# A change to a kernel

A Trainium2 kernel in Tile. Each change is traced through the code before it is run; then its result is given, and at the end why.

## The inputs

From the reference program:

~~~python
D_MODEL = 1024
BATCH = 1
SEQ = 512
DEPTH = 2
N_MIXERS = 2
N_MLA_LAYERS = (DEPTH + 1) // 2
N_SGU_LAYERS = DEPTH // 2
MLA_HEADS = 8
QK_NOPE_DIM = 128
QK_ROPE_DIM = 64
QK_HEAD_DIM = QK_NOPE_DIM + QK_ROPE_DIM
V_HEAD_DIM = 128
Q_LORA_RANK = 256
KV_LORA_RANK = 128
ROPE_THETA = 10000.0
Q_BLOCK = 128
SGU_CHUNK = 128
SGU_WIDTH = 2 * D_MODEL
SGU_GROUPS = 8
SGU_GROUP_DIM = SGU_WIDTH // SGU_GROUPS
FFN_HIDDEN = 4 * D_MODEL
NORM_EPS = 1e-6
LN_EPS = 1e-5
kernel_name = "hybrid_mla_chunked_sgu_trunk"
_first_inputs = setup_inputs
_narrow_inputs = setup_inputs
~~~

The reference program's inputs, by name, type and shape:

~~~text
x: float32 [1, 512, 1024]
positions: int32 [1, 512]
norm_mix: float32 [2, 1024]
norm_ffn: float32 [2, 1024]
final_norm: float32 [1024]
mla_w_dkv: float32 [1, 1024, 448]
mla_q_norm: float32 [1, 256]
mla_kv_norm: float32 [1, 128]
mla_w_uq: float32 [1, 256, 1536]
mla_w_ukv: float32 [1, 128, 2048]
mla_w_o: float32 [1, 1024, 1024]
sgu_w_in: float32 [1, 1024, 4096]
sgu_ln_g: float32 [1, 2048]
sgu_ln_b: float32 [1, 2048]
sgu_w_spatial: float32 [1, 8, 128, 128]
sgu_b_spatial: float32 [1, 8, 128]
sgu_w_out: float32 [1, 2048, 1024]
ffn_w_up: float32 [2, 1024, 4096]
ffn_w_down: float32 [2, 4096, 1024]
~~~

## The kernel

This version passes the check below. Parts that the changes do not touch are left out, as marked.

~~~python
import math
from contextlib import ExitStack, contextmanager
from fractions import Fraction
import concourse.bass as bass
import concourse.tile as tile
from concourse import mybir
from concourse._compat import with_exitstack
from concourse.masks import make_identity
F32 = mybir.dt.float32
F32R = mybir.dt.float32r
I32 = mybir.dt.int32
AF = mybir.ActivationFunctionType
ALU = mybir.AluOpType
PSUM = bass.MemoryType.PSUM
P = 128
T = 512
NT = T // P
D = 1024
KD = D // P
NH = 8
RQ = 256
RKV = 128
SGW = 2048
EPS = 1e-6
# ... lines 25 to 32 left out
VECS = (
    ("norm_mix", 16), ("norm_ffn", 16), ("mla_q_norm", 2), ("mla_kv_norm", 1),
    ("sgu_ln_g", 16), ("sgu_ln_b", 16),
)
def _two_pi_pieces():
    x = 2 * Fraction("3.14159265358979323846264338327950288419716939937510582097494459")
    out = []
    for _ in range(5):
        q = Fraction(2) ** (math.floor(math.log2(float(x))) - 11)
        c = (x // q) * q
        out.append(float(c))
        x -= c
    return out
@with_exitstack
def trunk(ctx: ExitStack, tc: tile.TileContext, a):
    nc = tc.nc
# ... lines 49 to 55 stand in the diff
    def nm(s):
        count[0] += 1
# ... lines 58 to 65 stand in the diff
        kw = {} if bufs is None else {"bufs": bufs}
# ... lines 67 to 77 stand in the diff
        nc.scalar.copy(hl[0], src)
        low(eng or nc.vector, hl[1], src, hl[0])
        return hl
    edge = [None, None]
    def split_scaled(hl, src, g, square=None):
        h, l = hl
        edge[0] = nc.scalar.activation(h, src, AF.Copy, scale=g)
        if square is not None:
            nc.scalar.activation(square, src, AF.Square)
        edge[1] = nc.vector.scalar_tensor_tensor(
            out=l, in0=src, scalar=g, in1=h.bitcast(F32), op0=ALU.mult, op1=ALU.subtract
        )
        return hl
    @contextmanager
    def behind(ins):
        with tc.issue_after(ins[0].ins), tc.issue_after(ins[1].ins):
            yield
# ... lines 95 to 101 stand in the diff
        return w[r0 : r0 + rows, c0 : c0 + cols].rearrange("(k p) c -> p k c", p=P)
    @contextmanager
    def in_order():
        traced = nc.cur_bb.bb.instructions
        first = traced[-1] if len(traced) else None
        yield
        traced = list(nc.cur_bb.bb.instructions)
        at = 0 if first is None else next(
            k for k in reversed(range(len(traced))) if traced[k] is first
        ) + 1
        before = {}
# ... lines 113 to 128 left out
    ident = pers.tile([P, P], F32, name="ident")
    make_identity(nc, ident)
    ones = pers.tile([P, P], F32, name="ones")
    nc.vector.memset(ones, 1.0)
    ones_r = pers.tile([P, P], F32R, name="ones_r")
    nc.scalar.copy(ones_r, ones)
    mhalf = pers.tile([P, NT], F32, name="mhalf")
# ... lines 136 to 142 stand in the diff
    aab = pers.tile([P, NT, 32], F32, name="aab")
    G = pers.tile([P, nrow], F32, name="G")
    def gcol(key, k):
        return G[:, off[key] + k : off[key] + k + 1]
    def tok_sums(sq):
        st = psum()
        for i in range(NT):
            nc.tensor.matmul(
                st[:, i : i + 1], lhsT=sq[:, i * P : (i + 1) * P], rhs=ones[:, 0:1],
                start=True, stop=True,
            )
        return st[:, 0:NT]
    def inv_sqrt(v):
        r = small()
        nc.gpsimd.tensor_tensor(out=r, in0=v, in1=mhalf, op=ALU.pow)
        return r
    def diagonals(r):
        dg = tmp((P, NT, P))
        nc.vector.tensor_tensor(
            out=dg, in0=ident.unsqueeze(1).broadcast_to([P, NT, P]),
            in1=r.unsqueeze(2).broadcast_to([P, NT, P]), op=ALU.mult,
        )
        return dg.rearrange("p i q -> p (i q)")
    def row_form(dg, parts=False):
        ps = psum()
        if not parts:
            nc.tensor.matmul(ps, lhsT=ones, rhs=dg, start=True, stop=True)
        else:
# ... lines 171 to 208 stand in the diff
    gx = [None] * KD
    dkv = [None, None]
    cuts = (0, 1, 2, 4, 6, 8)
# ... lines 212 to 217 stand in the diff
    mask = latents.tile([P, T], F32, name="mask")
    with tc.tile_pool(name="start", bufs=1) as stp:
        rows = stp.tile([nrow, P], F32, name="rows")
        nc.sync.dma_start(rows, a["vecs"])
# ... lines 222 to 233 stand in the diff
            if c == 0:
                nc.sync.dma_start(posi, a["positions"].rearrange("b (i p) -> (b i) p", p=P))
                nc.sync.dma_start(invf, a["inv_freq"].partition_broadcast(P))
        posf = stp.tile([NT, P], F32, name="posf")
        def angles():
            def stile(s):
                return stp.tile([P, NT, 32], F32, tag="ang", name=nm(s), bufs=6)
            nc.gpsimd.tensor_tensor(
                out=ang, in0=pos.unsqueeze(2).broadcast_to([P, NT, 32]),
                in1=invf.unsqueeze(1).broadcast_to([P, NT, 32]), op=ALU.mult,
# ... lines 244 to 246 left out
            def rounded(q, step):
                k = stile("k")
                if step == 1.0:
                    ts(out=k, in0=q, scalar1=MAGIC, scalar2=None, op0=ALU.add)
                    ts(out=k, in0=k, scalar1=MAGIC, scalar2=None, op0=ALU.subtract)
                else:
                    ts(out=k, in0=q, scalar1=1.0 / step, scalar2=MAGIC, op0=ALU.mult, op1=ALU.add)
                    ts(out=k, in0=k, scalar1=MAGIC, scalar2=step, op0=ALU.subtract, op1=ALU.mult)
                return k
            q = stile("q")
            ts(out=q, in0=ang, scalar1=0.5 / math.pi, scalar2=None, op0=ALU.mult)
# ... lines 258 to 262 left out
            yield
            parts = []
# ... lines 265 to 267 left out
            ):
                part = stp.tile([P, NT, 32], F32, tag="part", name=nm("part"), bufs=13)
                nc.scalar.activation(part, k, AF.Copy, scale=C[c])
                parts.append(part)
            yield
            for part in parts:
                nc.gpsimd.tensor_sub(ang, ang, part)
            yield
            ts = nc.vector.tensor_scalar
            ts(out=q, in0=ang, scalar1=0.5 / math.pi, scalar2=None, op0=ALU.mult)
            yield
            k = stile("k")
            ts(out=k, in0=q, scalar1=MAGIC, scalar2=None, op0=ALU.add)
            yield
            ts(out=k, in0=k, scalar1=MAGIC, scalar2=None, op0=ALU.subtract)
            for c in range(3):
                yield
                nc.vector.scalar_tensor_tensor(
                    out=ang, in0=k, scalar=-C[c], in1=ang, op0=ALU.mult, op1=ALU.add
                )
            yield
            ts(out=ang, in0=ang, scalar1=3.1415925, scalar2=-3.1415925, op0=ALU.min, op1=ALU.max)
            yield
            nc.vector.scalar_tensor_tensor(
                out=aab, in0=ang, scalar=-1.0, in1=ang, op0=ALU.mult, op1=ALU.max
            )
# ... lines 294 to 310 stand in the diff
                dkv[b] = wtiles(4, 448)
            h, l = dkv[b]
            s = slice(k0, k0 + cuts[c + 1] - cuts[c])
            split((h[:, s, :], l[:, s, :]), draw[c])
        def dkv_mm(m, k, terms=None):
            if lat[m] is None:
                lat[m] = psum()
            h, l = dkv[k // 4]
            cs = slice(col[m], col[m] + P)
            mm3(
                lat[m], (h[:, k % 4, cs], l[:, k % 4, cs]), gx[k], k == 0, k == KD - 1,
                terms or (0, 1, 2),
            )
        sums = stp.tile([P, NC, NT], F32, name="sums")
        def x_squares(c):
            n = cuts[c + 1] - cuts[c]
# ... lines 327 to 333 stand in the diff
            for m in range(4):
                dkv_mm(m, k, terms)
        warm = psum()
        for _ in range(WARM):
            nc.tensor.transpose(warm[:, 0:P], ident, ident)
        gps = psum()
        nc.tensor.transpose(gps[:, 0:nrow], rows, ident[0:nrow, 0:nrow])
        pos = stp.tile([P, NT], F32, name="pos")
        with in_order():
# ... lines 343 to 350 left out
            pps = psum()
            nc.tensor.transpose(pps[:, 0:NT], posf, ident[0:NT, 0:NT])
# ... lines 353 to 358 left out
            turn = angles()
            next(turn)
            mms(0, (1, 2))
            x_tr(2)
            x_tr(3)
# ... lines 364 to 379 stand in the diff
                x_squares(c)
            mms(2)
            x_tr(6)
            x_tr(7)
# ... lines 384 to 391 stand in the diff
            m = small()
            nc.vector.tensor_reduce(
                out=m, in_=sums.rearrange("p c i -> p i c"), axis=mybir.AxisListType.X, op=ALU.add
            )
            nc.vector.tensor_scalar(
                out=m, in0=m, scalar1=1.0 / D, scalar2=EPS, op0=ALU.mult, op1=ALU.add
            )
            nc.gpsimd.tensor_tensor(out=rx, in0=m, in1=mhalf, op=ALU.pow)
            for _ in turn:
                pass
    with tc.tile_pool(name="att", bufs=1) as att:
# ... lines 403 to 409 stand in the diff
        def chained(sq, n, scale):
            st = tok_sums(sq)
            m = small()
            nc.vector.tensor_tensor(out=m, in0=st, in1=rx2, op=ALU.mult)
            nc.vector.tensor_scalar(
                out=m, in0=m, scalar1=1.0 / n, scalar2=EPS, op0=ALU.mult, op1=ALU.add
            )
            r = inv_sqrt(m)
            def rest():
                r2 = small()
                nc.vector.scalar_tensor_tensor(
                    out=r2, in0=r, scalar=scale, in1=rx, op0=ALU.mult, op1=ALU.mult
                )
                return r2
            return rest
        def rope(eng, src, n, cs, sn, dst, new=tmp):
            s4 = src.rearrange("p n (e f) -> p n e f", e=2)
            A, B = new((P, n, 2, 32)), new((P, n, 2, 32))
            eng.tensor_tensor(
                out=A, in0=s4, in1=cs.unsqueeze(2).broadcast_to([P, n, 2, 32]), op=ALU.mult
            )
            eng.tensor_tensor(
                out=B, in0=s4, in1=sn.unsqueeze(2).broadcast_to([P, n, 2, 32]), op=ALU.mult
            )
            eng.tensor_sub(dst[:, :, 0:32], A[:, :, 0, :], B[:, :, 1, :])
            eng.tensor_add(dst[:, :, 32:64], A[:, :, 1, :], B[:, :, 0, :])
        def stack():
            return att.tile([P, 4, 2, 64], F32R, tag="pt", name=nm("st"), bufs=10)
        qps = [None] * NT
        def q_rope_mm(i):
            qps[i] = psum()
            isl = slice(i * P, (i + 1) * P)
            for k in range(2):
                mm3(
                    qps[i], (cq[k][0][:, isl], cq[k][1][:, isl]),
# ... lines 445 to 449 left out
        def q_rope(i):
            if i < 2:
                eng, qs = nc.vector, qps[i].rearrange("p (h c) -> p h c", h=NH)
            else:
                eng, qs = nc.gpsimd, space[:, 0].rearrange("p (h c) -> p h c", h=NH)
# ... lines 455 to 465 left out
        def q_stack(i):
            qst[i] = []
            for hh in range(2):
                st = stack()
# ... lines 470 to 474 left out
        def q_rope_tr(i, hh):
# ... lines 476 to 481 left out
            for h4 in range(4):
                dst = qr[hh * 4 + h4][:, i * P : (i + 1) * P]
                src = ps[:, h4 * P : (h4 + 1) * P]
# ... lines 485 to 489 left out
        def query(h):
            ps = psum()
            cs = slice(h * P, (h + 1) * P)
# ... lines 493 to 499 left out
        def value_products(h, i2):
            ps = psum()
            for j in range(2):
                isl = slice((i2 * 2 + j) * P, (i2 * 2 + j + 1) * P)
# ... lines 504 to 507 left out
            return lambda: V.__setitem__((h // 2, i2), split(pair(gxp, "g"), ps))
# ... lines 509 to 512 left out
        def k_tile(shape=(P, NT, 64)):
            return att.tile(list(shape), F32, tag="kr", name=nm("kr"), bufs=4)
        def k_rope_tr():
            for v in range(2):
                ps = psum()
                for i in range(NT):
                    nc.tensor.transpose(
                        ps[:, i * P : (i + 1) * P],
                        krs[v][:, i].rearrange("p e f -> p (e f)").bitcast(F32), ident,
                    )
                t = att.tile([P, T], F32R, name=f"krT{v}")
                nc.scalar.copy(t, ps)
                krT2.append(t)
        with in_order():
            for k in range(4, KD):
                dkv_mm(2, k)
            sq_kv = tmp()
            nc.scalar.activation(sq_kv, lat[2], AF.Square)
            for k in range(4, KD):
                dkv_mm(0, k)
            sq_q = tmp()
            split_scaled(cq[0], lat[0], gcol("mla_q_norm", 0), sq_q)
            qrw = uq_part(128, 192)
            nc.scalar.activation(sin, ang, AF.Sin)
            nc.scalar.activation(cos, aab, AF.Sin, scale=-1.0, bias=halfpi)
            rx2 = small()
            nc.vector.tensor_mul(rx2, rx, rx)
            rkv = chained(sq_kv, RKV, 1.0)()
            dg = diagonals(rkv)
            for k in range(4, KD):
                dkv_mm(1, k)
            sq = tmp()
            split_scaled(cq[1], lat[1], gcol("mla_q_norm", 1), sq)
            nc.gpsimd.tensor_add(sq_q, sq_q, sq)
            qnw = uq_part(0, 128)
            for k in range(4, KD):
                dkv_mm(3, k)
# ... lines 550 to 567 stand in the diff
            kv_part(0, 2)
            q_rope_mm(0)
            q_rope(0)
            nrq = nrq_rest()
            rq = small()
            nc.gpsimd.tensor_scalar(
                out=rq, in0=nrq, scalar1=-1.0, scalar2=None, op0=ALU.mult
            )
            kps = psum()
            for i in range(NT):
                nc.tensor.transpose(kps[:, i * P : (i + 1) * P], krT[:, i * P : (i + 1) * P], ident)
# ... lines 579 to 581 left out
            nc.vector.tensor_tensor(
                out=kr, in0=kps.rearrange("p (i c) -> p i c", c=P)[:, :, 64:128],
                in1=rx.unsqueeze(2).broadcast_to([P, NT, 64]), op=ALU.mult,
# ... lines 585 to 589 left out
            krs = [stack() for _ in range(2)]
            for e in range(2):
                nc.scalar.copy(krs[0][:, :, e, :], kro)
            q_rope(1)
            for e in range(2):
                low(nc.vector, krs[1][:, :, e, :], kro, krs[0][:, :, 0, :])
# ... lines 596 to 612 left out
        def scores(h):
            sums, rs = small(), small()
# ... lines 615 to 621 left out
            for i in range(NT):
                n = (i + 1) * P
                isl = slice(i * P, (i + 1) * P)
# ... lines 625 to 633 left out
                nc.vector.tensor_tensor_reduce(
                    out=sm[:, 0:n], in0=s, in1=mask[:, T - n : T], scale=-1.0, scalar=-NEG,
                    op0=ALU.add, op1=ALU.min, accum_out=mx,
                )
                nc.gpsimd.tensor_mul(mx, mx, rq[:, i : i + 1])
                p = att.tile([P, n], F32, tag=f"p{i}", name=nm("p"), bufs=1)
                marks[0] = nc.scalar.activation(
                    p, sm[:, 0:n], AF.Exp, scale=nrq[:, i : i + 1], bias=mx,
                    accum_out=sums[:, i : i + 1],
# ... lines 643 to 650 left out
        def probs_tr(h):
            ps = [psum() for _ in range(3)]
            for i in range(NT):
                for j in range(i + 1):
                    b, c = place[j]
                    c += (i - j) * P
                    nc.tensor.transpose(
                        ps[b][:, c : c + P], pr[h, i][:, j * P : (j + 1) * P], ident
                    )
            out = []
            for b, w in ((0, 512), (1, 512), (2, 256)):
                hl = tuple(t[:, 0:w] for t in pair(att, "pt", 10))
                out.append(split(hl, ps[b][:, 0:w]))
            pt[h] = out
        O = {}
        def attend(h):
            ps = psum()
            for j in range(NT):
                vs = slice((j % 2) * 256 + (h % 2) * P, (j % 2) * 256 + (h % 2 + 1) * P)
                vv = V[h // 2, j // 2]
                b, c = place[j]
                ww = slice(c, c + (NT - j) * P)
                mm3(
                    ps[:, j * P : T], (vv[0][:, vs], vv[1][:, vs]),
                    (pt[h][b][0][:, ww], pt[h][b][1][:, ww]), j == 0, j == NT - 1,
                )
# ... lines 677 to 706 stand in the diff
                waiting.pop(0)()
        splits = []
        def sgo(n):
            for _ in range(min(n, len(splits))):
                splits.pop(0)()
# ... lines 712 to 715 left out
        with behind(marks):
# ... lines 717 to 720 left out
        with behind(marks):
            kv_part(4, NH)
        for h in range(NH):
            if h in (3, 5):
                parts, pieces = project(0, (h - 3) // 2, cut=2)
                splits += parts
                waiting += pieces
            probs_tr(h)
            first, second = (keys, query) if h in (1, 3) else (query, keys)
            if 1 <= h and h + 2 < NH:
                first(h + 2)
            if h + 1 < NH:
                scores(h + 1)
            if h + 2 < NH:
# ... lines 735 to 739 left out
            if h % 2 == 0 and h + 2 < NH:
                values(h + 2)
            pgo(h)
        go(8)
        for u in range(2):
# ... lines 745 to 819 stand in the diff
        v = sg.tile([P, NT, SGW], F32, name="v")
        st = sg.tile([P, NT, 4, 6], F32, name="st")
        mv = sg.tile([P, NT, 2], F32, name="mv")
        def staged(i):
            return v[:, 2 * i : 2 * i + 2, SGW - 512 :].rearrange("p a (b t) -> p a b t", t=P)
# ... lines 825 to 838 left out
        def mix_transposed(gg):
            ps = psum()
            for g4 in range(4):
                nc.tensor.transpose(ps[:, g4 * P : (g4 + 1) * P], wsp[:, gg, g4, :], ident)
            nc.scalar.copy(wt_half(gg), ps)
        def mix_shifts(gg):
            ps = psum()
            nc.tensor.matmul(ps, lhsT=ones, rhs=wt_half(gg), start=True, stop=True)
            for g4 in range(4):
                for e in range(2):
                    j = 2 * (gg * 4 + g4) + e
                    nc.vector.scalar_tensor_tensor(
                        out=Bt[:, j, :], in0=ps[:, g4 * P : (g4 + 1) * P],
                        scalar=gcol("sgu_ln_b", j), in1=bsp[:, gg, g4, :],
                        op0=ALU.mult, op1=ALU.add,
                    )
        for c in range(4):
            acc = [psum() for _ in range(NT)]
            for kk in range(2):
                wh, wl = unit(wview(w_in, kk * 512, 512, SGW + c * 512, 512), 4, 512)
                for i in range(NT):
                    isl = slice(i * P, (i + 1) * P)
                    for k4 in range(4):
                        k = kk * 4 + k4
                        mm3(
                            acc[i], (gx[k][0][:, isl], gx[k][1][:, isl]),
# ... lines 865 to 871 stand in the diff
                if kk == 0 and c == 2:
                    mix_shifts(0)
                    mix_shifts(1)
            for i in range(NT):
                vc = v[:, i, c * 512 : (c + 1) * 512]
                nc.scalar.activation(vc, acc[i], AF.Gelu, scale=r[:, i : i + 1])
                nc.vector.bn_stats(out=st[:, i, c, :], in_=vc)
            if c == 0:
                rb = row_form(dg, True)
        wu = None
        uu = {}
        def u_tile(j):
            nonlocal wu
            if j % 2 == 0:
                wu = unit(wview(w_in, 0, D, j * P, 256), KD, 256)
            ps = psum()
            cs = slice((j % 2) * P, (j % 2 + 1) * P)
            for k in range(KD):
                mm3(ps, (wu[0][:, k, cs], wu[1][:, k, cs]), gx[k], k == 0, k == KD - 1)
            t = tmp()
            nc.vector.tensor_tensor(out=t, in0=ps, in1=rb, op=ALU.mult)
            nc.scalar.activation(t, t, AF.Gelu)
            uu[j] = t
        def mixed_tile(j):
            ps = psum()
# ... lines 897 to 901 left out
            m = tmp((P, NT, P))
            nc.vector.scalar_tensor_tensor(
                out=m, in0=ps.rearrange("p (i t) -> p i t", t=P), scalar=gcol("sgu_ln_g", j),
                in1=Bt[:, j : j + 1, :].broadcast_to([P, NT, P]), op0=ALU.mult, op1=ALU.add,
            )
            m = m.rearrange("p i t -> p (i t)")
            nc.vector.tensor_mul(m, m, uu.pop(j))
# ... lines 909 to 924 stand in the diff
        var = small()
        nc.vector.tensor_scalar(out=var, in0=mv[:, :, 1], scalar1=LN_EPS, scalar2=None, op0=ALU.add)
        rstd = inv_sqrt(var)
        for i in range(NT):
            nc.vector.tensor_scalar(
                out=v[:, i, :], in0=v[:, i, :], scalar1=mv[:, i, 0:1], scalar2=rstd[:, i : i + 1],
                op0=ALU.subtract, op1=ALU.mult,
            )
        u_tile(1)
        waiting = []
        hid = []
        def go(n):
            for _ in range(min(n, len(waiting))):
                waiting.pop(0)()
        for j in range(16):
            go(2)
            hid.append(mixed_tile(j))
            go(2)
            if j + 2 < 16:
                u_tile(j + 2)
            if j % 2:
                assert not waiting
# ... lines 947 to 997 stand in the diff
                )
            def mean(i, e, rest):
                m = small(1)
                nc.vector.tensor_scalar(
                    out=m, in0=ssum[:, i, e : e + 1], scalar1=1.0 / D, scalar2=rest,
                    op0=ALU.mult, op1=ALU.add,
                )
                return m
            def inverse(m):
                r = small(1)
                nc.gpsimd.tensor_tensor(out=r, in0=m, in1=mhalf[:, 0:1], op=ALU.pow)
                return r
# ... lines 1010 to 1018 stand in the diff
                block(i, 512, 512, 1)
                finish(i)
            block(2, 0, 512, 0)
            block(2, 512, 512, 1)
            finish(2)
            i = NT - 1
            z = [tmp() for _ in range(2)]
            m = EPS
            for e, (c0, cols) in enumerate(((0, 512), (512, 256), (768, 256))):
# ... lines 1028 to 1034 stand in the diff
            nc.vector.tensor_scalar(out=z[1], in0=z[1], scalar1=r, scalar2=None, op0=ALU.mult)
# ... lines 1036 to 1042 stand in the diff
]
def kernel(**inputs):
    import numpy as np
    import concourse.bacc as bacc
    from concourse.bass_utils import run_bass_kernel_spmd
    nc = bacc.Bacc("TRN2", target_bir_lowering=False, num_devices=1)
    arrays = {n: np.ascontiguousarray(inputs[n]) for n in _INS}
    arrays["vecs"] = np.concatenate([np.asarray(inputs[n]).reshape(-1, P) for n, _ in VECS])
    arrays["inv_freq"] = (10000.0 ** (-np.arange(0, 64, 2) / 64)).astype(np.float32)
    aps = {}
    for n, v in arrays.items():
        aps[n] = nc.dram_tensor(f"in_{n}", v.shape, mybir.dt.from_np(v.dtype), kind="ExternalInput").ap()
    aps["out"] = nc.dram_tensor("out_0", (1, T, D), F32, kind="ExternalOutput").ap()
# ... lines 1056 to 1059 left out
~~~

## The check

Each version is built for the chip and then run in the instruction-level simulator with its race detector on. The run must end, and the outputs must be finite and agree with the reference within bounds. A version can fail by a data race, a semaphore race, a deadlock, NaN or inf, wrong values, a read of memory that it has not written, or a refusal by the build. The simulator fills memory that was never written with NaN and refuses most reads of bytes that still belong to an earlier tile. Tile gives a tile its slot at its first write; tiles of one tag take their slots in the order in which the code first writes them, while other ready work may be reordered; a deadlock over slots is found when the kernel is built.

## Change 1, to the kernel above

~~~diff
--- before.py
+++ after.py
@@ -49,7 +49,6 @@
     pers = ctx.enter_context(tc.tile_pool(name="pers", bufs=1))
     gxp = ctx.enter_context(tc.tile_pool(name="gxp", bufs=16))
     wp = ctx.enter_context(tc.tile_pool(name="wp", bufs=3))
-    tp = ctx.enter_context(tc.tile_pool(name="tp", bufs=7))
     sp = ctx.enter_context(tc.tile_pool(name="sp", bufs=12))
     psp = ctx.enter_context(tc.tile_pool(name="psp", bufs=8, space=PSUM))
     count = [0]
@@ -58,8 +57,20 @@
         return f"{s}_{count[0]}"
     def psum():
         return psp.tile([P, T], F32, tag="ps", name=nm("ps"))
-    def tmp(shape=(P, T)):
-        return tp.tile(list(shape), F32, tag="t", name=nm("t"))
+    scratch = []
+    raws = []
+    @contextmanager
+    def stage(n_raw, n):
+        with tc.tile_pool(name=nm("rp"), bufs=n_raw) as r, tc.tile_pool(name=nm("tp"), bufs=n) as p:
+            raws.append(r)
+            scratch.append(p)
+            yield
+            raws.pop()
+            scratch.pop()
+    def raw_tile(shape, name="wr"):
+        return raws[-1].tile(list(shape), F32, tag="wr", name=nm(name))
+    def tmp(shape=(P, T), tag="t", **kw):
+        return scratch[-1].tile(list(shape), F32, tag=tag, name=nm(tag), **kw)
     def small(n=NT):
         return sp.tile([P, n], F32, tag=f"s{n}", name=nm("s"))
     def pair(pool, tag, bufs=None, n=T):
@@ -67,11 +78,13 @@
         h = pool.tile([P, n], F32R, tag=tag, name=nm("h"), **kw)
         l = pool.tile([P, n], F32R, tag=tag, name=nm("l"), **kw)
         return h, l
-    def mm3(out, l, r, start, stop, terms=(0, 1, 2)):
+    def mm3(out, l, r, start, stop, terms=(0, 1, 2), **kw):
         (lh, ll), (rh, rl) = l, r
         for t in terms:
             lhsT, rhs = ((lh, rh), (lh, rl), (ll, rh))[t]
-            nc.tensor.matmul(out, lhsT=lhsT, rhs=rhs, start=start and t == 0, stop=stop and t == 2)
+            nc.tensor.matmul(
+                out, lhsT=lhsT, rhs=rhs, start=start and t == 0, stop=stop and t == 2, **kw
+            )
     def low(eng, l, src, h):
         return eng.tensor_sub(l, src, h.bitcast(F32))
     def split(hl, src, eng=None):
@@ -95,7 +108,7 @@
     def wtiles(n1, n2):
         return tuple(wp.tile([P, n1, n2], F32R, tag=t, name=nm(t)) for t in ("wh", "wl"))
     def unit(src, n1, n2):
-        raw = wp.tile([P, n1, n2], F32, tag="wr", name=nm("wr"), bufs=2)
+        raw = raw_tile((P, n1, n2), "wr")
         nc.sync.dma_start(raw, src)
         return split(wtiles(n1, n2), raw)
     def wview(w, r0, rows, c0, cols):
@@ -136,7 +149,7 @@
     nc.vector.memset(mhalf, -0.5)
     halfpi = pers.tile([P, 1], F32, name="halfpi")
     nc.vector.memset(halfpi, math.pi / 2)
-    x = [pers.tile([P, T], F32, name=f"x{k}") for k in range(KD)]
+    x = pers.tile([P, NT, D], F32, name="x")
     sin = pers.tile([P, NT, 32], F32, name="sin")
     cos = pers.tile([P, NT, 32], F32, name="cos")
     ang = pers.tile([P, NT, 32], F32, name="ang")
@@ -171,38 +184,32 @@
             h, l = dg
             nc.tensor.matmul(ps, lhsT=ones_r, rhs=h, start=True, stop=False)
             nc.tensor.matmul(ps, lhsT=ones_r, rhs=l, start=False, stop=True)
-        rb = tp.tile([P, T], F32, tag="rb", name=nm("rb"), bufs=1)
+        rb = tmp(tag="rb", bufs=1)
         nc.scalar.copy(rb, ps)
         return rb
     class Norm:
         def __init__(self):
-            self.acc = None
-        def add(self, k):
-            if self.acc is None:
-                self.acc = tp.tile([P, T], F32, tag="acc", name=nm("acc"), bufs=1)
-                nc.scalar.activation(self.acc, x[k], AF.Square)
-            else:
-                sq = tmp()
-                nc.scalar.activation(sq, x[k], AF.Square)
-                eng = nc.vector if k == KD - 1 else nc.gpsimd
-                eng.tensor_add(self.acc, self.acc, sq)
-        def rows(self, new):
-            h, l = split(new(), self.acc)
-            st = psum()
-            for i in range(NT):
-                isl = slice(i * P, (i + 1) * P)
-                for x_, start in ((h, True), (l, False)):
-                    nc.tensor.matmul(
-                        st[:, 2 * i : 2 * i + 2], lhsT=x_[:, isl], rhs=ones_r[:, 0:2],
-                        start=start, stop=not start,
-                    )
+            self.sums = sp.tile([P, NT, 2], F32, tag="ss", name=nm("ss"), bufs=2)
+        def add(self, i, u):
+            sq = tmp()
+            nc.scalar.activation(
+                sq, x[:, i, u * 512 : (u + 1) * 512], AF.Square,
+                accum_out=self.sums[:, i, u : u + 1],
+            )
+        def mean(self):
             m = small()
+            nc.vector.tensor_tensor(
+                out=m, in0=self.sums[:, :, 0], in1=self.sums[:, :, 1], op=ALU.add
+            )
             nc.vector.tensor_scalar(
-                out=m, in0=st[:, 0 : 2 * NT].rearrange("p (i e) -> p i e", e=2)[:, :, 0],
-                scalar1=1.0 / D, scalar2=EPS, op0=ALU.mult, op1=ALU.add,
-            )
-            r = inv_sqrt(m)
-            return r, split(new(), diagonals(r))
+                out=m, in0=m, scalar1=1.0 / D, scalar2=EPS, op0=ALU.mult, op1=ALU.add
+            )
+            return m
+    def features(k, g):
+        ps = psum()
+        for i in range(NT):
+            nc.tensor.transpose(ps[:, i * P : (i + 1) * P], x[:, i, k * P : (k + 1) * P], ident)
+        return split_scaled(pair(gxp, "g"), ps, g)
     wd = a["mla_w_dkv"][0]
     col = (0, 128, 256, 320)
     lat = [None] * 4
@@ -212,6 +219,7 @@
     NC = len(cuts) - 1
     rx = small()
     lp = ctx.enter_context(ExitStack())
+    lp.enter_context(stage(2, 7))
     latents = lp.enter_context(tc.tile_pool(name="latents", bufs=1))
     cq = [pair(latents, "c", 6) for _ in range(2)]
     ckv = pair(latents, "c", 6)
@@ -222,12 +230,11 @@
         posi = stp.tile([NT, P], I32, name="posi")
         invf = stp.tile([P, 32], F32, name="invf")
         xsrc = a["x"].rearrange("b (i p) d -> p (b i) d", p=P)
-        xin, draw = [], []
+        draw = []
         for c in range(NC):
             n = cuts[c + 1] - cuts[c]
-            t = stp.tile([P, NT, n * P], F32, name=f"xin{c}")
-            nc.sync.dma_start(t, xsrc[:, :, cuts[c] * P : cuts[c + 1] * P])
-            xin.append(t)
+            cs = slice(cuts[c] * P, cuts[c + 1] * P)
+            nc.sync.dma_start(x[:, :, cs], xsrc[:, :, cs])
             t = stp.tile([P, n, 448], F32, name=f"draw{c}")
             nc.sync.dma_start(t, wview(wd, cuts[c] * P, n * P, 0, 448))
             draw.append(t)
@@ -294,17 +301,14 @@
             yield
         xps = {}
         def x_tr(k):
-            c = max(c for c in range(NC) if cuts[c] <= k)
             xps[k] = psum()
             for i in range(NT):
                 nc.tensor.transpose(
                     xps[k][:, i * P : (i + 1) * P],
-                    xin[c][:, i, (k - cuts[c]) * P : (k - cuts[c] + 1) * P], ident,
+                    x[:, i, k * P : (k + 1) * P], ident,
                 )
         def x_split(k):
-            gx[k] = split_scaled(pair(gxp, "g"), xps[k], gcol("norm_mix", k))
-        def x_copy(k):
-            nc.scalar.copy(x[k], xps.pop(k))
+            gx[k] = split_scaled(pair(gxp, "g"), xps.pop(k), gcol("norm_mix", k))
         def dkv_split(c):
             b, k0 = cuts[c] // 4, cuts[c] % 4
             if k0 == 0:
@@ -327,7 +331,8 @@
             for i in range(NT):
                 junk = stp.tile([P, n * P], F32, tag=f"sq{n}", name=nm("sq"), bufs=2)
                 nc.vector.tensor_tensor_reduce(
-                    out=junk, in0=xin[c][:, i, :], in1=xin[c][:, i, :], scale=1.0, scalar=0.0,
+                    out=junk, in0=x[:, i, cuts[c] * P : cuts[c + 1] * P],
+                    in1=x[:, i, cuts[c] * P : cuts[c + 1] * P], scale=1.0, scalar=0.0,
                     op0=ALU.mult, op1=ALU.add, accum_out=sums[:, c, i : i + 1],
                 )
         def mms(k, terms=None):
@@ -364,16 +369,12 @@
             x_split(2)
             dkv_split(2)
             x_split(3)
-            x_copy(0)
-            x_copy(1)
             mms(1)
             x_tr(4)
             x_tr(5)
             x_split(4)
             dkv_split(3)
             x_split(5)
-            x_copy(2)
-            x_copy(3)
             next(turn)
             next(turn)
             for c in range(3):
@@ -384,8 +385,6 @@
             x_split(6)
             dkv_split(4)
             x_split(7)
-            for k in range(4, 8):
-                x_copy(k)
             mms(3)
             x_squares(3)
             x_squares(4)
@@ -403,7 +402,7 @@
         wuq = a["mla_w_uq"][0].rearrange("(k p) (h c) -> p k h c", p=P, h=NH)
         def uq_part(c0, c1):
             n = c1 - c0
-            raw = wp.tile([P, 2, NH, n], F32, tag="wr", name=nm("wq"), bufs=2)
+            raw = raw_tile((P, 2, NH, n), "wq")
             for k in range(2):
                 nc.sync.dma_start(raw[:, k], wuq[:, k, :, c0:c1])
             return split(wtiles(2, NH * n), raw.rearrange("p k h c -> p k (h c)"))
@@ -550,18 +549,18 @@
             rkv_b = row_form(dg)
             krT = tmp()
             nc.scalar.copy(krT, lat[3])
-            cn = tp.tile([P, T], F32, tag="acc", name="cn", bufs=1)
+            cn = tmp(tag="acc", bufs=1)
             nc.vector.scalar_tensor_tensor(
                 out=cn, in0=lat[2], scalar=gcol("mla_kv_norm", 0), in1=rkv_b,
                 op0=ALU.mult, op1=ALU.mult,
             )
             split(ckv, cn)
-            kvr = wp.tile([P, NH, 256], F32, tag="wr", name="kvr", bufs=2)
+            kvr = raw_tile((P, NH, 256), "kvr")
             nc.sync.dma_start(kvr, a["mla_w_ukv"][0].rearrange("p (h c) -> p h c", h=NH))
             kvw = wtiles(NH, 256)
             def kv_part(h0, h1):
                 split(tuple(t[:, h0:h1, :] for t in kvw), kvr[:, h0:h1, :])
-            space = wp.tile([P, 4, T], F32, tag="wr", name="space", bufs=2)
+            space = raw_tile((P, 4, T), "space")
             q_rope_mm(2)
             nrq_rest = chained(sq_q, RQ, -SCALE)
             q_rope(2)
@@ -677,30 +676,29 @@
             O[h] = split(pair(att, "qo", 13), ps)
         wo = a["mla_w_o"][0]
         def project(h0, u, after=None, cut=1):
-            raw = wp.tile([P, 4, 512], F32, tag="wr", name=nm("wr"), bufs=2)
+            raw = raw_tile((P, 4, 512), "wr")
             nc.sync.dma_start(raw, wview(wo, h0 * P, 512, u * 512, 512))
             wh, wl = wtiles(4, 512)
             def part(k):
                 with behind(marks):
                     split((wh[:, k : k + cut, :], wl[:, k : k + cut, :]), raw[:, k : k + cut, :])
-            def piece(d4):
-                d = u * 4 + d4
+            us = slice(u * 512, (u + 1) * 512)
+            def piece(i):
                 ps = psum()
-                cs = slice(d4 * P, (d4 + 1) * P)
+                isl = slice(i * P, (i + 1) * P)
                 for k in range(4):
-                    mm3(ps, (wh[:, k, cs], wl[:, k, cs]), O[h0 + k], k == 0, k == 3)
-                nc.vector.tensor_add(x[d], x[d], ps)
+                    oh, ol = O[h0 + k]
+                    mm3(ps, (oh[:, isl], ol[:, isl]), (wh[:, k, :], wl[:, k, :]), k == 0, k == 3)
+                nc.vector.tensor_add(x[:, i, us], x[:, i, us], ps)
                 if after is not None:
-                    after(d)
+                    after(i, u)
             return (
                 [lambda k=k: part(k) for k in range(0, 4, cut)],
-                [lambda d4=d4: piece(d4) for d4 in range(4)],
-            )
-        next_gx = [None] * KD
+                [lambda i=i: piece(i) for i in range(NT)],
+            )
         norm = Norm()
-        def after(d):
-            next_gx[d] = split_scaled(pair(gxp, "g"), x[d], gcol("norm_ffn", d))
-            norm.add(d)
+        def after(i, u):
+            norm.add(i, u)
         waiting = []
         def go(n):
             for _ in range(min(n, len(waiting))):
@@ -745,75 +743,122 @@
             parts, pieces = project(4, u, after, 4)
             for f in parts + pieces:
                 f()
+        gx0 = [features(k, gcol("norm_ffn", k)) for k in range(KD)]
     lp.close()
-    def ffn(layer, gx, norm, pool, nbuf, after, meanwhile=None, last=None):
+    def ffn(layer, gx, norm, pool, after=None, last=None):
         w_up, w_dn = a["ffn_w_up"][layer], a["ffn_w_down"][layer]
-        rb = None
-        waiting = []
-        hid = []
-        def square(ps):
-            t = tmp()
+        m = norm.mean()
+        r2 = small()
+        nc.vector.reciprocal(r2, m)
+        H = T // 2
+        def quarter():
+            return tuple(pool.tile([P, 4, H], F32R, tag="q", name=nm("q"), bufs=10) for _ in range(2))
+        def accumulate(i, u, ps):
+            xs = x[:, i, u * 512 : (u + 1) * 512]
             nc.vector.scalar_tensor_tensor(
-                out=t, in0=ps, scalar=0.0, in1=rb, op0=ALU.max, op1=ALU.mult
-            )
-            s = tmp()
-            nc.scalar.activation(s, t, AF.Square)
-            h, l = pair(pool, "hid", nbuf)
-            nc.scalar.activation(h, t, AF.Square)
-            low(nc.vector, l, s, h)
-            hid.append((h, l))
+                out=xs, in0=ps, scalar=r2[:, i : i + 1], in1=xs, op0=ALU.mult, op1=ALU.add
+            )
+        def raw_weights(src):
+            raw = raw_tile((P, 4, 512), "wr")
+            nc.sync.dma_start(raw, src)
+            return raw
+        def product(acc, l, r, first):
+            for b in range(2):
+                bs = slice(b * P, (b + 1) * P)
+                for k in range(4):
+                    mm3(
+                        acc[b], (l[0][:, k, bs], l[1][:, k, bs]), (r[0][:, k, :], r[1][:, k, :]),
+                        first and k == 0, k == 3, skip_group_check=True,
+                    )
         for c in range(4):
-            hid.clear()
+            s = pool.tile([P, 8, T], F32, tag="s", name=nm("s"))
+            a11, a12 = s[:, 0:4, 0:H], s[:, 4:8, 0:H]
+            a21, a22 = s[:, 0:4, H:T], s[:, 4:8, H:T]
             for u in range(4):
-                src = wview(w_up, 0, D, c * 1024 + u * 256, 256)
-                if c == 0 and u == 1:
-                    with behind(edge):
-                        wh, wl = unit(src, KD, 256)
-                else:
-                    wh, wl = unit(src, KD, 256)
+                wh, wl = unit(wview(w_up, 0, D, c * 1024 + u * 256, 256), KD, 256)
                 for f in range(2):
                     ps = psum()
                     cs = slice(f * P, (f + 1) * P)
                     for k in range(KD):
                         mm3(ps, (wh[:, k, cs], wl[:, k, cs]), gx[k], k == 0, k == KD - 1)
-                    waiting.append(ps)
-                    if c == u == 0:
-                        if f == 1:
-                            r, dg = norm.rows(lambda: pair(pool, "hid", nbuf))
-                        continue
-                    if rb is None:
-                        rb = row_form(dg, True)
-                    for ps in waiting:
-                        square(ps)
-                    waiting.clear()
-                if c == 3 and meanwhile is not None:
-                    meanwhile(u)
+                    t = tmp()
+                    nc.scalar.activation(t, ps, AF.Relu)
+                    nc.scalar.activation(s[:, u * 2 + f, :], t, AF.Square)
+                if u == 1:
+                    A11 = split(quarter(), a11)
+            A12 = split(quarter(), a12)
             if c == 3 and last is not None:
-                last(hid)
+                last(r2, accumulate, raw_weights, (A11, A12, split(quarter(), a21), split(quarter(), a22)))
                 break
-            for u in range(4):
-                wh, wl = unit(wview(w_dn, c * 1024, 1024, u * 256, 256), 8, 256)
-                for f in range(2):
-                    d = u * 2 + f
-                    ps = psum()
-                    cs = slice(f * P, (f + 1) * P)
-                    for k in range(8):
-                        mm3(ps, (wh[:, k, cs], wl[:, k, cs]), hid[k], k == 0, k == 7)
-                    nc.vector.tensor_add(x[d], x[d], ps)
-                    if c == 3:
-                        after(d)
-    gx0 = next_gx
-    next_gx1 = [None] * KD
+            def wq(kh, u):
+                return raw_weights(wview(w_dn, c * 1024 + kh * 512, 512, u * 512, 512))
+            sub = nc.vector.tensor_sub
+            b11, b21 = wq(0, 0), wq(1, 0)
+            A22 = split(quarter(), a22)
+            nc.vector.tensor_add(a22, a21, a22)
+            nc.vector.tensor_sub(a21, a11, a21)
+            nc.vector.tensor_sub(a11, a22, a11)
+            S2 = split(quarter(), a11)
+            X, Y = [psum() for _ in range(2)], [psum() for _ in range(2)]
+            B = split(wtiles(4, 512), b11)
+            product(X, A11, B, True)
+            for b in range(2):
+                accumulate(b, 0, X[b])
+            B = split(wtiles(4, 512), b21)
+            b12, b22 = wq(0, 1), wq(1, 1)
+            Z = [psum() for _ in range(2)]
+            product(Z, A12, B, True)
+            for b in range(2):
+                accumulate(b, 0, Z[b])
+                if c == 3:
+                    after(b, 0)
+            sub(b11, b12, b11)
+            t2 = raw_tile((P, 4, 512), "wr")
+            sub(t2, b22, b11)
+            B = split(wtiles(4, 512), t2)
+            product(X, S2, B, False)
+            for b in range(2):
+                accumulate(b, 1, X[b])
+            sub(b21, b21, t2)
+            sub(b12, b22, b12)
+            S3 = split(quarter(), a21)
+            B = split(wtiles(4, 512), b12)
+            product(X, S3, B, False)
+            for b in range(2):
+                accumulate(2 + b, 1, X[b])
+            B = split(wtiles(4, 512), b21)
+            product(X, A22, B, False)
+            for b in range(2):
+                accumulate(2 + b, 0, X[b])
+                if c == 3:
+                    after(2 + b, 0)
+            sub(a12, a12, a11)
+            S1 = split(quarter(), a22)
+            B = split(wtiles(4, 512), b11)
+            product(Y, S1, B, True)
+            for b in range(2):
+                accumulate(2 + b, 1, Y[b])
+                if c == 3:
+                    after(2 + b, 1)
+            S4 = split(quarter(), a12)
+            B = split(wtiles(4, 512), b22)
+            product(Y, S4, B, False)
+            for b in range(2):
+                accumulate(b, 1, Y[b])
+                if c == 3:
+                    after(b, 1)
     norm1 = Norm()
-    def after_mlp0(d):
-        next_gx1[d] = split_scaled(pair(gxp, "g"), x[d], gcol("norm_mix", KD + d))
-        norm1.add(d)
-    with tc.tile_pool(name="ffn0", bufs=1) as fp:
-        ffn(0, gx0, norm, fp, 30, after_mlp0)
-    gx = next_gx1
-    next_gx2 = [None] * KD
+    def after_mlp0(i, u):
+        norm1.add(i, u)
+        if (i, u) == (3, 0):
+            gx1.extend(features(k, gcol("norm_mix", KD + k)) for k in range(4))
+    gx1 = []
+    with stage(4, 4), tc.tile_pool(name="ffn0", bufs=1) as fp:
+        ffn(0, gx0, norm, fp, after_mlp0)
+        gx1.extend(features(k, gcol("norm_mix", KD + k)) for k in range(4, KD))
+    gx = gx1
     norm2 = Norm()
-    with tc.tile_pool(name="sgu", bufs=1) as sg:
+    with stage(2, 7), tc.tile_pool(name="sgu", bufs=1) as sg:
         w_in, w_out = a["sgu_w_in"][0], a["sgu_w_out"][0]
         wt = sg.tile([P, 8, P], F32, name="wt")
         Bt = sg.tile([P, 16, P], F32, name="Bt")
@@ -865,7 +910,8 @@
                             (wh[:, k4, :], wl[:, k4, :]), k == 0, k == KD - 1,
                         )
                 if kk == 0 and c == 0:
-                    r, dg = norm1.rows(lambda: pair(sg, "hid", 8))
+                    r = inv_sqrt(norm1.mean())
+                    dg = split(pair(sg, "hid", 8), diagonals(r))
                 if kk == 0 and c == 1:
                     mix_transposed(0)
                     mix_transposed(1)
@@ -909,16 +955,19 @@
             return split(pair(sg, "hid", 8), m)
         def gate_pieces(c, hid):
             wh, wl = unit(wview(w_out, c * 256, 256, 0, D), 2, D)
-            def piece(d):
+            def piece(u, i):
                 ps = psum()
-                cs = slice(d * P, (d + 1) * P)
+                us = slice(u * 512, (u + 1) * 512)
+                isl = slice(i * P, (i + 1) * P)
                 for k in range(2):
-                    mm3(ps, (wh[:, k, cs], wl[:, k, cs]), hid[k], k == 0, k == 1)
-                nc.vector.tensor_add(x[d], x[d], ps)
+                    mm3(
+                        ps, (hid[k][0][:, isl], hid[k][1][:, isl]), (wh[:, k, us], wl[:, k, us]),
+                        k == 0, k == 1,
+                    )
+                nc.vector.tensor_add(x[:, i, us], x[:, i, us], ps)
                 if c == 7:
-                    next_gx2[d] = split_scaled(pair(gxp, "g"), x[d], gcol("norm_ffn", KD + d))
-                    norm2.add(d)
-            return [lambda d=d: piece(d) for d in range(KD)]
+                    norm2.add(i, u)
+            return [lambda u=u, i=i: piece(u, i) for u in range(2) for i in range(NT)]
         u_tile(0)
         for i in range(NT):
             nc.vector.bn_aggr(out=mv[:, i, :], in_=st[:, i])
@@ -947,51 +996,39 @@
                 waiting = gate_pieces(j // 2, hid)
                 hid = []
         go(8)
-    with tc.tile_pool(name="ffn1", bufs=1) as fp:
+        gx2 = [features(k, gcol("norm_ffn", KD + k)) for k in range(KD)]
+    with stage(4, 4), tc.tile_pool(name="ffn1", bufs=1) as fp:
         gb = fp.tile([P, D], F32, name="gb")
         nc.sync.dma_start(gb, a["final_norm"].partition_broadcast(P))
-        y = fp.tile([P, NT, D], F32, name="y")
         out = a["out"].rearrange("b (i p) d -> p (b i) d", p=P)
-        def x_tokens(u):
-            for d in (2 * u, 2 * u + 1):
-                ps = psum()
-                for i in range(NT):
-                    nc.tensor.transpose(
-                        ps[:, i * P : (i + 1) * P], x[d][:, i * P : (i + 1) * P], ident
-                    )
-                dst = y[:, :, d * P : (d + 1) * P]
-                src = ps.rearrange("p (i c) -> p i c", c=P)
-                if d % 2 == 0:
-                    nc.scalar.copy(dst, src)
-                else:
-                    nc.vector.tensor_copy(dst, src)
-        def last_products(hid):
+        def last_products(r2, accumulate, raw_weights, quarters):
             w_dn = a["ffn_w_down"][1]
             ws = {}
-            for uo in range(2):
-                for kk in range(2):
-                    src = wview(w_dn, 3 * 1024 + kk * 512, 512, uo * 512, 512)
-                    if uo + kk < 2:
-                        wh, wl = unit(src, 4, 512)
-                        parts = [(wh[:, k4, :], wl[:, k4, :]) for k4 in range(4)]
+            for u in range(2):
+                for kh in range(2):
+                    raw = raw_weights(wview(w_dn, 3 * 1024 + kh * 512, 512, u * 512, 512))
+                    if u + kh < 2:
+                        wh, wl = split(wtiles(4, 512), raw)
+                        parts = [(wh[:, k, :], wl[:, k, :]) for k in range(4)]
                     else:
-                        raw = wp.tile([P, 4, 512], F32, tag="wr", name=nm("wr"), bufs=2)
-                        nc.sync.dma_start(raw, src)
-                        parts = [split(pair(gxp, "g"), raw[:, k4, :]) for k4 in range(4)]
-                    for k4 in range(4):
-                        ws[uo, kk * 4 + k4] = parts[k4]
+                        parts = [split(pair(gxp, "g"), raw[:, k, :]) for k in range(4)]
+                    for k in range(4):
+                        ws[u, kh * 4 + k] = parts[k]
             ssum = fp.tile([P, NT, 3], F32, name="ssum")
             def block(i, c0, cols, e):
                 ps = psum()[:, 0:cols]
-                isl = slice(i * P, (i + 1) * P)
-                uo, w0 = c0 // 512, c0 % 512
+                bs = slice(i % 2 * P, (i % 2 + 1) * P)
+                u, w0 = c0 // 512, c0 % 512
                 for k in range(8):
+                    h, l = quarters[i // 2 * 2 + k // 4]
                     mm3(
-                        ps, (hid[k][0][:, isl], hid[k][1][:, isl]),
-                        tuple(t[:, w0 : w0 + cols] for t in ws[uo, k]), k == 0, k == 7,
+                        ps, (h[:, k % 4, bs], l[:, k % 4, bs]),
+                        tuple(t[:, w0 : w0 + cols] for t in ws[u, k]), k == 0, k == 7,
                     )
-                yy = y[:, i, c0 : c0 + cols]
-                nc.vector.tensor_add(yy, yy, ps)
+                yy = x[:, i, c0 : c0 + cols]
+                nc.vector.scalar_tensor_tensor(
+                    out=yy, in0=ps, scalar=r2[:, i : i + 1], in1=yy, op0=ALU.mult, op1=ALU.add
+                )
                 junk = tmp()
                 nc.scalar.activation(
                     junk[:, 0:cols], yy, AF.Square, accum_out=ssum[:, i, e : e + 1]
@@ -1010,9 +1047,9 @@
             def finish(i):
                 r = inverse(mean(i, 1, mean(i, 0, EPS)))
                 nc.vector.scalar_tensor_tensor(
-                    out=y[:, i, :], in0=y[:, i, :], scalar=r, in1=gb, op0=ALU.mult, op1=ALU.mult,
-                )
-                nc.sync.dma_start(out[:, i, :], y[:, i, :])
+                    out=x[:, i, :], in0=x[:, i, :], scalar=r, in1=gb, op0=ALU.mult, op1=ALU.mult,
+                )
+                nc.sync.dma_start(out[:, i, :], x[:, i, :])
             for i in range(0, 2):
                 block(i, 0, 512, 0)
             for i in range(0, 2):
@@ -1028,7 +1065,7 @@
                 block(i, c0, cols, e)
                 m = mean(i, e, m)
                 nc.vector.tensor_mul(
-                    z[c0 // 512][:, c0 % 512 : c0 % 512 + cols], y[:, i, c0 : c0 + cols],
+                    z[c0 // 512][:, c0 % 512 : c0 % 512 + cols], x[:, i, c0 : c0 + cols],
                     gb[:, c0 : c0 + cols],
                 )
             r = inverse(m)
@@ -1036,7 +1073,7 @@
             nc.scalar.activation(z[0], z[0], AF.Copy, scale=r)
             for uo in (1, 0):
                 nc.sync.dma_start(out[:, i, uo * 512 : (uo + 1) * 512], z[uo])
-        ffn(1, next_gx2, norm2, fp, 20, None, x_tokens, last_products)
+        ffn(1, gx2, norm2, fp, None, last_products)
 _INS = [
     "x", "positions", "final_norm", "mla_w_dkv", "mla_w_uq", "mla_w_ukv", "mla_w_o", "sgu_w_in",
     "sgu_w_spatial", "sgu_b_spatial", "sgu_w_out", "ffn_w_up", "ffn_w_down",
~~~

### Trace

1. The diff in order.
 - `tp` goes. `stage(n_raw, n)` opens a raw pool (tag "wr", `bufs=n_raw`) and a scratch pool.
 - `mm3` forwards keywords. `unit` takes its raw tile from `raw_tile`.
 - `x` becomes one `[P, NT, D]` token-major tile. `Norm` uses `accum_out` sums, and `features` transposes x.
 - The x input DMA writes `x` directly. `x_copy` goes.
 - `uq_part`, `kvr` and `space` move to `raw_tile`, under `stage(2, 7)`.
 - `project` and `gate_pieces` swap operands and give token-major outputs.
 - `ffn` becomes a seven-product 2x2 block scheme: tag "q" (10 buffers), tag "s" (1), "wr" with `stage(4, 4)`, PSUM lists X, Y, Z.
 - The last products and the output use `x` in place of `y`.

2. Who writes `x` before its first read? `nc.sync.dma_start(x[:, :, cs], xsrc[:, :, cs])` runs for the five cuts 0,1,2,4,6,8, so columns 0 to 1023 are covered. `x_tr(k)` reads columns k·128 to k·128+127: k = 0 lies in cut 0, k = 3 in cut 2, k = 7 in cut 4. Each reader has its writer.

3. Does `project` still compute the same sum? `lhsT` is `O[h][:, isl]`, features by 128 tokens, and `rhs` is `wh[:, k, :]`, 512 columns. The output is 128 tokens by 512 columns, one 2 KiB bank, added to `x[:, i, us]`. For i = 0 and i = 3 the slices agree. `gate_pieces` has the same form with two k terms. Both hold.

4. Norm: `add` writes `sums[:, i, u]` for each (i, u), and `mean` reads both halves. `project(4, u, after, 4)` calls `after` for u = 0, 1 and i = 0..3, so all eight columns are written before `norm.mean()`. In the ffn, `after` is called for (b,0), (2+b,0), (2+b,1), (b,1), again all eight. Tag "ss" has two buffers for three norms. The first norm's sums are last read at the start of ffn 0, well before `norm2.add`. Closed.

5. Is the block algebra right? `a22` becomes S1 = A21+A22, `a21` becomes S3 = A11−A21, `a11` becomes S2 = S1−A11, and `a12` becomes S4 = A12−S2. A11, A12 and A22 are split before these overwrites. `sub(b11, b12, b11)` gives T1; `sub(t2, b22, b11)` gives T2 = B22−T1; b21 becomes B21−T2; b12 becomes T3 = B22−B12.
 - C11 gets A11·B11 and A12·B21.
 - C12 gets X after S2·T2, then Y = S1·T1 + S4·B22.
 - C22 gets X after S3·T3, then S1·T1.
 - C21 gets X after A22·(B21−T2).
 These are the correct four blocks. The squared ReLU is scaled by `r2`, the reciprocal of the mean square, per token, which is the squared inverse norm. Values hold.

6. Is adding to X after `stop` and a vector read sound? X[b] is a whole bank. Only the first product starts it; later ones pass `first=False`. The Trainium skill's PSUM page says the written bits stay set until the next first-flagged matmul on that bank and quadrant, that the stop flag has no effect, and that a synchronised read of a partial sum mid-group is allowed. Closed. Six banks at most are held by X, Y and Z, leaving two for other use.

7. Tag "q": A11, A12, A22 and S2 take eight of ten; S3 brings it to ten. S1 takes the slots of A11, whose product was earlier, and S4 takes those of A12. No cycle there.

8. Tag "wr" in the ffn: `with stage(4, 4)` gives `n_raw` = 4, so four slots. By hand for c = 0:
 - The four up units take and release their raws.
 - `b11, b21 = wq(0, 0), wq(1, 0)` take two slots, `b12, b22 = wq(0, 1), wq(1, 1)` the other two.
 - `t2 = raw_tile((P, 4, 512), "wr")` asks the same pool and tag for a fifth, at its first write `sub(t2, b22, b11)`.
 
 Can one of the four be released before that write?

9. b11 is an input of that very write, and is read later by `split(wtiles(4, 512), b11)` for Y. b22 is an input too, and is read last by the final split. b21 is read and written by `sub(b21, b21, t2)`, which needs t2. These three cannot be released first.

10. b12 remains. Its accessors after its load are `sub(b11, b12, b11)`, `sub(b12, b22, b12)` and `split(wtiles(4, 512), b12)`. None takes t2 as data, so could reordering let them run first? The split writes a new pair of tags "wh" and "wl". Before it in the code stands `B = split(wtiles(4, 512), t2)`, with the same tags. Tiles of one tag are first written in code order, so the b12 pair comes after the t2 pair, and that pair reads t2. The cycle is: t2's slot waits for b12's release, which waits for the b12 split, which waits for the t2 split, which waits for t2. No order of ready work breaks it.

11. Could an earlier raw leave a spare slot? The pool has four in total, and b11, b21, b12 and b22 hold all of them by DMA. The tile sizes are equal (8 KiB a partition), and no slot is divided.

12. Would space refuse first? The ffn 1 stage holds x 16, gxp 32, wp 48, raws 32, scratch 8, "q" 40, "s" 16 and gb 4 KiB: 196 KiB, plus a few KiB of constants and small tiles, against about 208 KiB. The printed lines show no overflow.

13. Weighing: the algebra, PSUM accumulation and x layout hold. The fifth "wr" tile in a four-slot pool is certain on every schedule, and first occurs in ffn 0 at c = 0. The forecast is a slot deadlock that the build finds.

Verdict before the run: it deadlocks (chance of passing: 4 in 100).

### Result

The version deadlocked.

~~~text
DeadlockException: Deadlock detected!
Tile wr_585_2459 (needed by I-2460, InstTensorTensor from kernel.py::817) is waiting for a slot of tag 'wr' of pool 'rp_530' (bufs=4); all of that tag's slots are held by wr_567_2373, wr_568_2375, wr_581_2426, wr_582_2428.
If the tiles on a line above must be live at the same time, raise bufs= for their tag or give some of them another tag.
  line 1093, in kernel: with tile.TileContext(nc) as tc:
~~~

## Trying a fix

Step 10 found this cycle. In the message, `wr_585_2459` is `t2`, first written by I-2460; the four holders in `rp_530` (bufs=4) are b11, b21, b12 and b22. Splitting T3 before `t2` releases b12, whereas a fifth buffer costs 8 KiB beside step 12's 196.

~~~diff
--- before.py
+++ after.py
@@ -814,4 +814,6 @@
                     after(b, 0)
             sub(b11, b12, b11)
+            sub(b12, b22, b12)
+            B3 = split(wtiles(4, 512), b12)
             t2 = raw_tile((P, 4, 512), "wr")
             sub(t2, b22, b11)
@@ -821,8 +823,6 @@
                 accumulate(b, 1, X[b])
             sub(b21, b21, t2)
-            sub(b12, b22, b12)
             S3 = split(quarter(), a21)
-            B = split(wtiles(4, 512), b12)
-            product(X, S3, B, False)
+            product(X, S3, B3, False)
             for b in range(2):
                 accumulate(2 + b, 1, X[b])
~~~

The last access of b12 no longer depends on `t2`, so its slot can serve that tile. `B3` stays live across the S2 product, using one of three "wh" and "wl" slots; T2 and the changed b21 use the others in turn. Product order and values are unchanged, and no space is added. The remaining risk is a later deadlock or race that the first deadlock hid. Chance of passing: 85 in 100.

The patched version passed the check.

The patched version passed the check, which bears out the cycle that step 10 names; it was not run on a chip. The patch cures the fault: b12 now has its last access before `t2` needs a slot. The seven products and their order stay. A fifth raw buffer at both `stage(4, 4)` lines would also give `t2` a slot. In ffn 1 it would bring the tiles that step 12 lists to 204 KiB, before the constants and small tiles, so it may not fit in about 208 KiB.

## Why change 1 failed

The deciding rule, from the statement of the check and the message: a tile takes its slot at its first write, tiles of a tag are first written in code order, and a slot is free only after its holder's last access. Before the change, each raw tile in `ffn` went through `unit`: one load, then one split, with no write to another raw tile in between.

On a chip. The build stops while the instructions are being ordered, so no program exists and nothing reaches a chip.

The trace in hindsight. The forecast was right. Step 8 decided it by counting a fifth raw tile, and steps 9 and 10 by showing that no holder can leave first.

Step 7's count of tag "q" agrees with the code: each split of `quarter()` takes two tiles, so A11, A12, A22, S2 and S3 fill ten.

The tiles that step 12 lists sum to 196 KiB; how much `pers` adds to them rests partly on left-out lines. The result leaves values of the failing version undecided. The patched version keeps the same buffers and the same products, so its pass bears out the algebra of step 5, the accumulation of step 6 and the fit in space, for the build and the simulator.

To carry over. When a change adds a raw or scratch tile to a tag, count the tiles of that tag that must be live at the new tile's first write, its own operands included, and compare with `bufs`; check too whether a shared tag such as "wh" forces a holder's last reader to come later.
